# Ordering on the Vector engine between the shared key/value head-norm loop and the second layer's row scaling, in a raw-semaphore YOCO short-conv plus NSA kernel

A Trainium2 kernel in raw Bass, reviewed for correctness before it was run.

## The reference

~~~python
import math
import jax, jax.numpy as jnp
from jax import lax
import numpy as np
D_MODEL = 2048
BATCH = 1
SEQ = 256
DEPTH = 2
DEC_BATCH = 8
DEC_SEQ = 8
PAST_LEN = 2048
PAGE_SIZE = 128
N_A = DEPTH // 2
N_B = DEPTH - N_A
CONV_CH = D_MODEL
CONV_W = 3
N_HEADS = 16
N_KV = 4
GRP = N_HEADS // N_KV
HEAD_DIM = D_MODEL // N_HEADS
N_BRANCH = 3
BLK = 64
N_SEL = 16
WINDOW = 512
Q_BLK = 64
ROPE_THETA = 10000.0
EPS = 1e-6
NEG = -1e30
FORCE = 1e3
kernel_name = 'yoco_shortconv_nsa_step'
def rms_norm(x, g):
    xf = x.astype(jnp.float32)
    y = xf * lax.rsqrt(jnp.mean(xf * xf, axis=-1, keepdims=True) + EPS)
    return (y * g.astype(jnp.float32)).astype(x.dtype)
def rope(x, pos):
    half = x.shape[-1] // 2
    inv = ROPE_THETA ** (-jnp.arange(half, dtype=jnp.float32) / half)
    ang = pos.astype(jnp.float32)[:, None] * inv[None, :]
    shp = (pos.shape[0],) + (1,) * (x.ndim - 3) + (half,)
    c = jnp.cos(ang).reshape(shp)
    s = jnp.sin(ang).reshape(shp)
    xf = x.astype(jnp.float32)
    x1, x2 = xf[..., :half], xf[..., half:]
    return jnp.concatenate([x1 * c - x2 * s, x2 * c + x1 * s], axis=-1).astype(x.dtype)
def masked_softmax(s, mask):
    p = jax.nn.softmax(jnp.where(mask, s.astype(jnp.float32), NEG), axis=-1)
    return jnp.where(mask, p, 0.0)
def short_conv_layer(x, prev, g, w_in, w_conv, w_out):
    T = x.shape[1]
    u = rms_norm(x, g) @ w_in
    b_gate, c_gate, h, z = jnp.split(u, 4, axis=-1)
    c = c_gate * h
    cp = jnp.concatenate([prev.astype(c.dtype), c], axis=1)
    conv = w_conv[0] * cp[:, 0:T]
    for j in range(1, CONV_W):
        conv = conv + w_conv[j] * cp[:, j:j + T]
    y = jax.nn.silu(z) * (b_gate * conv)
    return x + y @ w_out, cp[:, T:]
def shared_kv(h, pos, g_kv, w_kv, g_k):
    B, T, _ = h.shape
    kv = (rms_norm(h, g_kv) @ w_kv).reshape(B, T, N_BRANCH, 2, N_KV, HEAD_DIM)
    k = rope(rms_norm(kv[:, :, :, 0], g_k[:, None, :]), pos)
    kv = jnp.stack([k, kv[:, :, :, 1]], axis=3)
    rows = kv[:, :, :2].reshape(B, T, 4, N_KV, HEAD_DIM)
    return rows, kv[:, :, 2]
def compress(rows, w_cmp):
    B, T = rows.shape[:2]
    nb = -(-T // BLK)
    rows = jnp.pad(rows, ((0, 0), (0, nb * BLK - T), (0, 0), (0, 0), (0, 0)))
    blocks = rows.reshape(B, nb, BLK, 2, N_KV, HEAD_DIM)
    kvc = jnp.einsum('bnlcgd,lcg->bncgd', blocks, w_cmp.astype(rows.dtype))
    blk_end = jnp.arange(nb, dtype=jnp.int32) * BLK + (BLK - 1)
    return kvc, blk_end
def nsa_branches(q, qpos, kvc, blk_end, gather_sel, kvw, kwpos):
    scale = HEAD_DIM ** -0.5
    s = jnp.einsum('bqgrd,bngd->bqgrn', q, kvc[:, :, 0]) * scale
    cmask = (blk_end[None, :] <= qpos[:, None])[None, :, None, None, :]
    p = masked_softmax(s, cmask)
    o_cmp = jnp.einsum('bqgrn,bngd->bqgrd', p.astype(q.dtype), kvc[:, :, 1])
    nb = kvc.shape[1]
    cur = (qpos // BLK)[None, :, None, None]
    j = jnp.arange(nb, dtype=jnp.int32)
    forced = ((j == 0) | (j == cur) | (j == cur - 1)).astype(jnp.float32)
    score = jnp.where(j <= cur, p.sum(axis=3) + FORCE * forced, NEG)
    _, idx = lax.top_k(score, min(N_SEL, nb))
    valid = idx <= cur
    ksv = gather_sel(idx)
    kpos = idx[..., None] * BLK + jnp.arange(BLK, dtype=jnp.int32)
    smask = valid[..., None] & (kpos <= qpos[None, :, None, None, None])
    s = jnp.einsum('bqgrd,bqgkld->bqgrkl', q, ksv[..., 0, :]) * scale
    Bq, Q, G, R = s.shape[:4]
    p = masked_softmax(s.reshape(Bq, Q, G, R, -1), smask.reshape(Bq, Q, G, 1, -1)).reshape(s.shape)
    o_sel = jnp.einsum('bqgrkl,bqgkld->bqgrd', p.astype(q.dtype), ksv[..., 1, :])
    s = jnp.einsum('bqgrd,bngd->bqgrn', q, kvw[:, :, 0]) * scale
    dpos = qpos[:, None] - kwpos[None, :]
    wmask = ((dpos >= 0) & (dpos < WINDOW) & (kwpos[None, :] >= 0))[None, :, None, None, :]
    p = masked_softmax(s, wmask)
    o_win = jnp.einsum('bqgrn,bngd->bqgrd', p.astype(q.dtype), kvw[:, :, 1])
    return jnp.stack([o_cmp, o_sel, o_win], axis=2)
def nsa_query(x, pos, g, w_qz, g_q):
    B, T, _ = x.shape
    HD = N_HEADS * HEAD_DIM
    u = rms_norm(x, g) @ w_qz
    q = rope(rms_norm(u[..., :HD].reshape(B, T, N_KV, GRP, HEAD_DIM), g_q), pos)
    z = jax.nn.silu(u[..., HD:4 * HD]).reshape(B, T, N_BRANCH, N_HEADS, HEAD_DIM)
    gate = jax.nn.sigmoid(u[..., 4 * HD:]).reshape(B, T, N_BRANCH, N_HEADS, 1)
    return q, z * gate
def nsa_out(x, o3, zg, w_out):
    B, T = x.shape[:2]
    o = (o3.reshape(B, T, N_BRANCH, N_HEADS, HEAD_DIM) * zg).sum(axis=2)
    return x + o.reshape(B, T, N_HEADS * HEAD_DIM) @ w_out
def prompt_forward(x, g_a, w_in_a, conv_w, w_out_a, g_kv, w_kv, g_k, w_cmp, g_b, w_qz, g_q, w_out_b):
    B, S, _ = x.shape
    pos = jnp.arange(S, dtype=jnp.int32)
    conv_states = []
    for layer in range(DEPTH):
        if layer < N_A:
            prev = jnp.zeros((B, CONV_W - 1, CONV_CH), x.dtype)
            x, st = short_conv_layer(x, prev, g_a[layer], w_in_a[layer], conv_w[layer], w_out_a[layer])
            conv_states.append(st)
            continue
        if layer == N_A:
            rows, win = shared_kv(x, pos, g_kv, w_kv, g_k)
            kvc, blk_end = compress(rows[:, :, 0:2], w_cmp)
            nb = kvc.shape[1]
            sel_blocks = rows[:, :, 2:4].reshape(B, nb, BLK, 2, N_KV, HEAD_DIM)
            win_pad = jnp.pad(win, ((0, 0), (WINDOW, 0), (0, 0), (0, 0), (0, 0)))
            n_qb = S // Q_BLK
            b_ids = jnp.repeat(jnp.arange(B, dtype=jnp.int32), n_qb)
            i_ids = jnp.tile(jnp.arange(n_qb, dtype=jnp.int32), B)
            gidx = jnp.arange(N_KV, dtype=jnp.int32)[None, None, :, None]
            def item(args):
                qi, b, i = args
                qpos = i * Q_BLK + jnp.arange(Q_BLK, dtype=jnp.int32)
                sel_b = sel_blocks[b]
                gather = lambda idx: sel_b[idx, :, :, gidx]
                kvw = lax.dynamic_slice_in_dim(win_pad[b], i * Q_BLK, WINDOW + Q_BLK, axis=0)[None]
                kwpos = i * Q_BLK - WINDOW + jnp.arange(WINDOW + Q_BLK, dtype=jnp.int32)
                return nsa_branches(qi[None], qpos, kvc[b][None], blk_end, gather, kvw, kwpos)[0]
        lb = layer - N_A
        q, zg = nsa_query(x, pos, g_b[lb], w_qz[lb], g_q[lb])
        q_items = q.reshape(B * n_qb, Q_BLK, N_KV, GRP, HEAD_DIM)
        o3 = lax.map(item, (q_items, b_ids, i_ids)).reshape(B, S, N_BRANCH, N_KV, GRP, HEAD_DIM)
        x = nsa_out(x, o3, zg, w_out_b[lb])
    win_state = win[:, S - min(WINDOW, S):]
    return x, jnp.stack(conv_states), rows, win_state
def sample_forward(x, state_conv, cache_kv, state_win, page_table, g_a, w_in_a, conv_w, w_out_a,
                   g_kv, w_kv, g_k, w_cmp, g_b, w_qz, g_q, w_out_b):
    Bd, T, _ = x.shape
    page = cache_kv.shape[1]
    past = page_table.shape[1] * page
    pos = past + jnp.arange(T, dtype=jnp.int32)
    conv_states = []
    for layer in range(DEPTH):
        if layer < N_A:
            x, st = short_conv_layer(x, state_conv[layer], g_a[layer], w_in_a[layer], conv_w[layer], w_out_a[layer])
            conv_states.append(st)
            continue
        if layer == N_A:
            rows, win = shared_kv(x, pos, g_kv, w_kv, g_k)
            past_cmp = cache_kv[page_table, :, 0:2].reshape(Bd, past, 2, N_KV, HEAD_DIM)
            kvc, blk_end = compress(jnp.concatenate([past_cmp.astype(rows.dtype), rows[:, :, 0:2]], axis=1), w_cmp)
            nb_past = past // BLK
            nb_new = kvc.shape[1] - nb_past
            bpp = page // BLK
            pool_blocks = cache_kv.reshape(cache_kv.shape[0], bpp, BLK, 4, N_KV, HEAD_DIM)
            new_sel = jnp.pad(rows[:, :, 2:4], ((0, 0), (0, nb_new * BLK - T), (0, 0), (0, 0), (0, 0)))
            new_sel = new_sel.reshape(Bd, nb_new, BLK, 2, N_KV, HEAD_DIM)
            bidx = jnp.arange(Bd, dtype=jnp.int32)[:, None, None, None]
            gidx = jnp.arange(N_KV, dtype=jnp.int32)[None, None, :, None]
            def gather(idx):
                jp = jnp.minimum(idx, nb_past - 1)
                phys = page_table[bidx, jp // bpp]
                old = pool_blocks[phys, jp % bpp, :, 2:4, gidx].astype(new_sel.dtype)
                new = new_sel[bidx, jnp.clip(idx - nb_past, 0, nb_new - 1), :, :, gidx]
                return jnp.where((idx >= nb_past)[..., None, None, None], new, old)
            kvw = jnp.concatenate([state_win.astype(win.dtype), win], axis=1)
            kwpos = past - state_win.shape[1] + jnp.arange(kvw.shape[1], dtype=jnp.int32)
        lb = layer - N_A
        q, zg = nsa_query(x, pos, g_b[lb], w_qz[lb], g_q[lb])
        o3 = nsa_branches(q, pos, kvc, blk_end, gather, kvw, kwpos)
        x = nsa_out(x, o3, zg, w_out_b[lb])
    win_state = kvw[:, kvw.shape[1] - min(WINDOW, kvw.shape[1]):]
    return x, jnp.stack(conv_states), rows, win_state
def setup_inputs(seed: int = 0) -> dict:
    key = jax.random.key(seed)
    ks = jax.random.split(key, 18)
    n_pages = PAST_LEN // PAGE_SIZE
    n_used = DEC_BATCH * n_pages
    n_pool = n_used + max(1, n_used // 4)
    win_buf = min(WINDOW, PAST_LEN)
    HD = N_HEADS * HEAD_DIM
    def nrm(k, shape, scale=1.0):
        return jax.random.normal(k, shape, jnp.float32) * scale
    return {
        'x_prompt': nrm(ks[0], (BATCH, SEQ, D_MODEL)),
        'x_sample': nrm(ks[1], (DEC_BATCH, DEC_SEQ, D_MODEL)),
        'state_conv': nrm(ks[2], (N_A, DEC_BATCH, CONV_W - 1, CONV_CH)),
        'cache_kv': nrm(ks[3], (n_pool, PAGE_SIZE, 4, N_KV, HEAD_DIM)),
        'state_win': nrm(ks[4], (DEC_BATCH, win_buf, 2, N_KV, HEAD_DIM)),
        'page_table': jax.random.permutation(ks[5], n_pool)[:n_used].reshape(DEC_BATCH, n_pages).astype(jnp.int32),
        'g_a': 1.0 + nrm(ks[6], (N_A, D_MODEL), 0.02),
        'w_in_a': nrm(ks[7], (N_A, D_MODEL, 4 * CONV_CH), D_MODEL ** -0.5),
        'conv_w': nrm(ks[8], (N_A, CONV_W, CONV_CH), CONV_W ** -0.5),
        'w_out_a': nrm(ks[9], (N_A, CONV_CH, D_MODEL), CONV_CH ** -0.5),
        'g_kv': 1.0 + nrm(ks[10], (D_MODEL,), 0.02),
        'w_kv': nrm(ks[11], (D_MODEL, N_BRANCH * 2 * N_KV * HEAD_DIM), D_MODEL ** -0.5),
        'g_k': 1.0 + nrm(ks[12], (N_BRANCH, HEAD_DIM), 0.02),
        'w_cmp': (1.0 + nrm(ks[13], (BLK, 2, N_KV), 0.1)) / BLK,
        'g_b': 1.0 + nrm(ks[14], (N_B, D_MODEL), 0.02),
        'w_qz': nrm(ks[15], (N_B, D_MODEL, 4 * HD + N_BRANCH * N_HEADS), D_MODEL ** -0.5),
        'g_q': 1.0 + nrm(ks[16], (N_B, HEAD_DIM), 0.02),
        'w_out_b': nrm(ks[17], (N_B, HD, D_MODEL), HD ** -0.5),
    }
def reference(x_prompt, x_sample, state_conv, cache_kv, state_win, page_table, g_a, w_in_a, conv_w,
              w_out_a, g_kv, w_kv, g_k, w_cmp, g_b, w_qz, g_q, w_out_b):
    y_prompt, conv_p, rows_p, win_p = prompt_forward(
        x_prompt, g_a, w_in_a, conv_w, w_out_a, g_kv, w_kv, g_k, w_cmp, g_b, w_qz, g_q, w_out_b)
    y_sample, conv_s, rows_s, win_s = sample_forward(
        x_sample, state_conv, cache_kv, state_win, page_table, g_a, w_in_a, conv_w, w_out_a,
        g_kv, w_kv, g_k, w_cmp, g_b, w_qz, g_q, w_out_b)
    return (y_prompt, y_sample, conv_p, conv_s, rows_p, rows_s, win_p, win_s)
_drawn_inputs = setup_inputs
def setup_inputs(seed=0):
    import zlib
    import numpy as np
    out = dict(_drawn_inputs(seed))
    spreads = {}
    factors = {'cache_kv': 3.613, 'g_kv': 2.858, 'g_k': 4.137, 'w_cmp': 8.0, 'g_b': 8.0, 'g_q': 8.0}
    for name, (base, spread) in spreads.items():
        noise = np.random.default_rng([zlib.crc32(name.encode()), seed]).standard_normal(out[name].shape)
        drawn = base * np.exp(spread * noise) if base else spread * noise
        out[name] = __import__('jax').numpy.asarray(drawn.astype(out[name].dtype))
    for name, factor in factors.items():
        out[name] = (out[name] * factor).astype(out[name].dtype)
    return out
~~~

## The kernel before

This version failed with a data race:

~~~text
RaceCondition: Single-core race (core 0)
WRITE(big) without proper synchronization with prior op READ(big) which is DVE instruction #424, but this WRITE is only synchronized with DVE instructions through #423.
Prior Instruction I-8409 : DVE TensorTensor wait:S[dchain]>=R[DVE_tmp_8406] out=[dt.float32@big_set+11920:[[30720, 128], [1, 640]]] in=[dt.float32@big_set+24336:[[30720, 128], [1, 640]], dt.float32@big_set+22416:[[30720, 128], [1, 640]]] op=AluOpType.add  update:S[rope_out]++1
Current Instruction I-8444 : DVE TensorScalarPtr out=[dt.float32@big_set+22416:[[30720, 128], [1, 320]]] in=[dt.float32@big_set+26240:[[30720, 128], [1, 320]], dt.float32@vecT_set+34:[[100, 128], [1, 1]], dt.float32@big_set+25280:[[30720, 128], [1, 320]]] op0=AluOpType.mult reverse0=False op1=AluOpType.mult reverse1=False apply_transpose=False is_tensor_scalar_addr=False is_scalar_tensor_tensor=True is_tensor_tensor_scan=False negate_second_output=False 
~~~

Parts that the change does not touch are left out, as marked.

~~~python
from contextlib import ExitStack
import numpy as np
import concourse.bass as bass
import concourse.mybir as mybir
F32 = mybir.dt.float32
FR = mybir.dt.float32r
BF16 = mybir.dt.bfloat16
I32 = mybir.dt.int32
ACT = mybir.ActivationFunctionType
ALU = mybir.AluOpType
AX = mybir.AxisListType
P = 128
D = 2048
KT = D // P
NP = 256
B, T = 8, 8
NS = B * T
NT = NP + NS
H, G = 16, 4
R = H // G
HD = 128
PAST, PAGE, BLK, WIN = 2048, 128, 64, 512
N_SEL = 16
NPG = PAST // PAGE
NBK = PAST // BLK
PBK = NP // BLK
MID = NBK - 2
KEEP = N_SEL - 3
EPS = 1e-6
NEG = -1e30
SCALE = HD ** -0.5
UNIT = 256
GATES = 3 * H
WS = 4
WSZ = KT // 4 * UNIT
GK = 2
GSZ = GK * UNIT
GPS = WSZ // GSZ
HS = 4
HALF = KT // 2 // GK
ZS = 2
CS = 2
CPG = 4
TPP = CPG * PAGE // P
GPSQ = NPG // CPG
VS = 4
VSZ = 2 * G * HD
TOK = ((0, P), (P, P), (NP, NS))
# ... lines 49 to 61 left out
T_USES = ([("keys", c, g) for c in range(2) for g in range(G)] + [("probs_win", 0, 0)]
# ... lines 63 to 65 left out
NTU = len(T_USES)
assert NTU % 2 == 0
CHUNKS = 1 + PAST // 512
NSU = CHUNKS + 4
NMU = 12
KEY_USE = (0, 2, 6, 8, 10)
VWIN_USE, VSEL_USE, V_USES = 4, 12, 20
def build(nc, ins, consts, outs, scratch):
# ... lines 74 to 77 left out
    with ExitStack() as ctx:
        def sem(name):
            return ctx.enter_context(nc.semaphore(name))
        ps = ctx.enter_context(nc.psum_tensor("ps", [P, 8, 512], F32))
        def sb(name, *shape, dt=F32):
            return ctx.enter_context(nc.sbuf_tensor(name, [P, *shape], dt))
# ... lines 84 to 96 left out
        WRING = 7168
# ... lines 98 to 101 left out
        BIG = 30720
# ... lines 103 to 119 left out
        VLO = WSZ + 2048
        assert ZS * GSZ <= WSZ and VLO + VS * VSZ <= WRING and VLO + VSZ >= WS * WSZ
        vslot = [wring[:, VLO + s * VSZ:VLO + (s + 1) * VSZ].rearrange("p (k c) -> p k c", k=2) for s in range(VS)]
        XLO = BIG - KT * NT
# ... lines 124 to 135 left out
        HEADS = tmp.at
# ... lines 137 to 162 left out
        LATE = main.at
        KTb = main.take(G, 512)
        Pp = KTb.rearrange("p g k -> p (g k)")[:, 0:4 * 384].rearrange("p (a q) -> p a q", a=4)
        S = main.take(WIN + NS + PAST + NS)
        PT = [main.take(4, P) for _ in range(2)]
# ... lines 168 to 191 left out
        WN, SL, SN = WIN, WIN + NS, WIN + NS + PAST
        KT_BANKS, VT_BANKS = (7, 3, 2), (0, 1, 6)
# ... lines 194 to 211 left out
        cs_store, x1_store, kv_store, wcopy = (sem(n) for n in ("cs_store", "x1_store", "kv_store", "wcopy"))
        sqr_out, hs_full, hv_out, hsd_out, rope_out, kcp_out = (sem(n) for n in (
            "sqr_out", "hs_full", "hv_out", "hsd_out", "rope_out", "kcp_out"))
        kt_full, kt_out, vt_out = sem("kt_full"), sem("kt_out"), sem("vt_out")
        pc_full, pc_out, pv_full, pv_out, vts_out = (sem(n) for n in ("pc_full", "pc_out", "pv_full", "pv_out", "vts_out"))
# ... lines 217 to 228 left out
        U_MIX, U_KV, U_QUERY, U_OUT = 64, 80, 104, 120
        G_Z = U_OUT * HALF
        ZG = 3 * KT // GK
        G_OUT = G_Z + B * ZG
        HDALL = H * HD
# ... lines 234 to 259 left out
        NORM_A, MIXED, NORM_KV, NORM_B, GATED = range(1, 6)
        RAWS = (NORM_A, NORM_KV, NORM_B)
# ... lines 262 to 269 left out
        N_CONSTS = 14 + P // (BLK // TPP)
# ... lines 271 to 398 left out
        def _(pool):
# ... lines 400 to 410 left out
            pool.sem_inc(y_free, 2)
            for count in (zc_used, b_used, kc_out, vc_out, vt_out, zu_free, m_full, kcp_out, kt_full, h_used, y_out, rope_out):
                pool.sem_inc(count, 1)
            nc.gpsimd.memset(w2[:], 0.0).then_inc(w2_zero, 1)
# ... lines 415 to 446 left out
            for n in range(HS):
                zsplit(0, n)
            pool.wait_ge(rope_out, 15)
            pool.wait_ge(vts_out, 2)
            pool.wait_ge(pv_out, 1)
# ... lines 452 to 469 left out
        def _(pe):
# ... lines 471 to 559 left out
            with pe.Fori(0, 3) as i:
                for n in range(8):
# ... lines 562 to 583 left out
                    if n == 7:
                        pe.wait_ge(rope_out, i * 2 + 2 + 1)
                        for tt, (t0, nt) in enumerate(TOK):
                            for g in range(G):
# ... lines 588 to 740 left out
                                  pcK[:, bass.ds(i // 2, 1), :].rearrange("p o n -> p (o n)"))
                last.then_inc(m_full, 1)
                pe.wait_ge(sel_ready, i + 1)
                for c in range(5):
                    bank = t_bank(c == 4)
                    if c < 4:
                        for p in range(4):
                            last = tr(ps[:, bank, p * P:(p + 1) * P], S[:, SL + (4 * c + p) * P:SL + (4 * c + p + 1) * P])
                    else:
                        last = tr(ps[0:NS, bank, 0:P], S[:, SN:SN + NS])
                    last.then_inc(t_full, 1)
                    if c == 0:
                        m_bank(9)
                    if c >= 1:
                        t_emptied("probs_sel", c - 1, 0)
                        pv(VSEL_USE + 2 * (c - 1), PT[(c - 1) % 2], c == 1)
                t_emptied("probs_new", 0, 0)
                pv_new(0)
                for c, (kt, qt) in enumerate(((0, 0), (0, 1), (1, 1))):
                    pe.wait_ge(pp_ready, i * 3 + qt + 1)
                    bank = t_bank()
                    for a in range(4):
                        last = tr(ps[:, bank, a * P:(a + 1) * P], Sp[:, qt, a, kt * P:(kt + 1) * P])
                    last.then_inc(t_full, 1)
                pe.wait_ge(pp_ready, i * 3 + 3)
                bank = t_bank()
                for t in range(2):
                    for qt in range(2):
                        last = tr(ps[0:PBK, bank, (t * 2 + qt) * P:(t * 2 + qt + 1) * P], pcs[:, qt * 2 + t, :])
                last.then_inc(t_full, 1)
                for br in range(2):
                    m_bank(10 + br)
                    if br == 0:
                        for c in range(3):
                            t_emptied("prompt", c, 0)
                    for t in range(2):
                        a = 2 * t + br
                        mm(ps[:, 7, t * NP:(t + 1) * NP], vst[:, br, 0, :], Pp[:, a, 0:NP], stop=False, skip_group_check=True)
                        last = mm(ps[:, 7, t * NP + P:(t + 1) * NP], vst[:, br, 1, :], Pp[:, a, NP:NP + P], start=False, skip_group_check=True)
                    last.then_inc(m_full, 1)
                m_bank(12)
                t_emptied("prompt_cmp", 0, 0)
                for t in range(2):
                    last = mm(ps[:, 7, t * NP:(t + 1) * NP], pvst[0:PBK, :], pcTp[0:PBK, t, :])
                last.then_inc(m_full, 1)
                assert t_at[0] == NTU
            pe.wait_ge(m_free, B * NMU + 1)
            with pe.Fori(0, 2) as i:
                for n in range(8):
                    u, half = n // 2, n % 2
                    if half == 0:
                        pe.wait_ge(y_free, i * 4 + u + 1)
                    for g in range(HALF):
                        split_wait(i * 32 + (G_OUT + n * HALF + g))
                        if u == 0 and g % 2 == 0:
                            pe.wait_ge(hn_out, 4 * (GATED - 1) + 2 * half + g // 2 + 1)
                        for tt, (t0, nt) in enumerate(TOK):
                            for k in range(GK):
                                h = half * 8 + g * GK + k
                                last = products(ps[0:nt, 3 * (u % 2) + tt, 0:UNIT],
                                                (hn_hi[:, h, t0:t0 + nt], hn_lo[:, h, t0:t0 + nt]),
                                                granule(g, k, slice(0, UNIT)), h == 0, False)
                        last.then_inc(w_used, 1)
                    if half == 1:
                        pe.wait_ge(xst_out, i * 4 + u + 1)
                        for tt, (t0, nt) in enumerate(TOK):
                            for j in range(2):
                                last = mm(ps[0:nt, 3 * (u % 2) + tt, j * P:(j + 1) * P], xst[u % 2][:, j, t0:t0 + nt], ident[:],
                                          start=False, stop=True, skip_group_check=True)
                        last.then_inc(y_full, 1)
        @block.vector
        def _(dve):
            v = nc.vector
            link = Chain(dve, dchain)
            v.memset(cpad[:, :, 0:2], 0.0)
            for kt in range(0, KT, 2):
                dve.wait_ge(tp_full, kt + 1)
                v.tensor_copy(xT[:, kt, :], ps[:, kt % 8, 0:NT]).then_inc(tpd_free, 1)
            dve.wait_ge(consts_in, 16 * N_CONSTS)
            dve.wait_ge(w2_zero, 1)
            for n, lo in enumerate((0, BLK)):
                v.tensor_copy(w2[lo:lo + BLK, :, :, n].rearrange("p c g -> p (c g)"), csb[lo:lo + BLK, 0, 0:2 * G]).then_inc(w2_done, 1)
            v.tensor_copy(tri[:], trif).then_inc(consts_used, 1)
            dve.wait_ge(vec_full, 1)
            v.tensor_copy(vecT[:], ps[:, 0, 0:100]).then_inc(vec_out, 1)
            dve.wait_ge(vec_full, 2)
            v.tensor_copy(stT.rearrange("p k c -> p (k c)"), ps[:, 1, 0:2 * B * KT]).then_inc(vec_out, 1)
            def rest(q, n, src):
                dve.wait_ge(hn_hid, 4 * (n - 1) + q + 1)
                for d, x in src(q):
                    ins = v.tensor_tensor(hn_lo[d], x, as_f32(hn_hi[d]), ALU.subtract)
                ins.then_inc(hn_out, 1)
            def scale_rows(n, gcol, buf):
                for q in range(4):
                    nq = len(buf)
                    if q >= nq:
                        rest(q - nq, n, normed(buf))
                        dve.wait_ge(hn_out, 4 * (n - 1) + q - nq + 1)
                    for kt in range(4 * q, 4 * q + 4):
                        ins = v.scalar_tensor_tensor(out=buf[q % nq][:, kt % 4, :], in0=xT[:, kt, :],
                                                     scalar=vecT[:, gcol + kt:gcol + kt + 1], in1=rstd, op0=ALU.mult, op1=ALU.mult)
                    ins.then_inc(hn_raw, 1)
                for q in range(4 - nq, 4):
                    rest(q, n, normed(buf))
            def norm(n, bank, gcol, filling):
                dve.wait_ge(sq_out, n)
                v.tensor_reduce(ssum, xsq.rearrange("p k t -> p t k"), AX.X, ALU.add).then_inc(sum_out, 1)
                dve.wait_ge(sum_full, n)
                v.tensor_scalar(rstd, ps[:, bank, 0:NT], 1.0 / D, EPS, ALU.mult, ALU.add).then_inc(var_out, 1)
                dve.wait_ge(sd_out, n)
                link(v.reciprocal(rstd, rstd))
                scale_rows(filling, gcol, hnf)
            norm(1, 2, 0, NORM_A)
            with dve.Fori(0, B) as i:
                link.enter(i, 14)
                def group(q):
                    pages = pg[q % CS]
                    dve.wait_ge(pg_full[q % CS], i * (16 * CPG * GPSQ // CS) + 16 * CPG * (q // CS + 1))
                    x = pages.rearrange("p t (c d) -> p (t c) d", d=HD)
                    link(v.tensor_tensor(x, x, wc[:].rearrange("p t c -> p (t c)").unsqueeze(2).to_broadcast([P, TPP * 2 * G, HD]), ALU.mult))
                    link(v.tensor_tensor(pages[:, 0:2], pages[:, 0:2], pages[:, 2:4], ALU.add))
                    v.tensor_tensor(pages[:, 0], pages[:, 0], pages[:, 1], ALU.add).then_inc(pg_summed, 1)
                group(0)
                group(1)
                done = lambda u: dve.wait_ge(w_used, (i * 8 + (1 + 2 * u + 2)) * HALF)
                done(1)
                dve.wait_ge(c_out, i + 1)
                v.tensor_tensor(cpad[:, :, 2:], csb[:, :, 0:NP], ps[:, 2:4, 0:NP], ALU.mult)
                for t in range(2):
                    ins = v.tensor_tensor(spad[:, t, :, 2:], csb[:, t, NP:NT].rearrange("p (b s) -> p b s", b=B),
                                          ps[:, 2 + t, NP:NT].rearrange("p (b s) -> p b s", b=B), ALU.mult)
                ins.then_inc(h_used, 1)
                for t in range(2):
                    ins = v.tensor_copy(spad[:, t, :, 0:2], stT[:, bass.ds(i * 2 + t, 1), :].rearrange("p o (b w) -> p (o b) w", w=2))
                link(ins)
                v.tensor_copy(cso[:, bass.ds(i * 2, 2), 0:2], cpad[:, :, NP:NP + 2])
                for t in range(2):
                    v.tensor_copy(cso[:, bass.ds(i * 2 + t, 1), 2:].rearrange("p o (b w) -> p (o b) w", w=2), spad[:, t, :, T:T + 2])
                for w in range(3):
                    for t in range(2):
                        tap = vecT[:, bass.ds(i * 2 + (48 + w * KT + t), 1)]
                        for o, a in ((bc[:, t, 0:NP], cpad[:, t, w:w + NP]),
                                     (bc[:, t, NP:NT].rearrange("p (b s) -> p b s", b=B), spad[:, t, :, w:w + T])):
                            if w == 0:
                                ins = v.tensor_scalar(o, a, tap, None, ALU.mult)
                            else:
                                ins = v.scalar_tensor_tensor(out=o, in0=a, scalar=tap, in1=o, op0=ALU.mult, op1=ALU.add)
                    link(ins)
                group(2)
                done(2)
                dve.wait_ge(e_out, i + 1)
                link(v.tensor_scalar(ez, ez, 1.0, None, ALU.add))
                link(v.reciprocal(ez, ez))
                ins = v.tensor_tensor(ez, ez, ps[:, 0:2, 0:NT], ALU.mult)
                ins.then_inc(zc_used, 1)
                group(3)
                done(3)
                ins = v.tensor_tensor(bc, bc, ps[:, 2:4, 0:NT], ALU.mult)
                ins.then_inc(b_used, 1)
                dve.wait_ge(b_used, i + 1 + 1)
                dve.wait_ge(zc_used, i + 1 + 1)
                v.tensor_tensor(yT[:, bass.ds(i * 2, 2), :], bc, ez, ALU.mult).then_inc(y_out, 1)
                dve.wait_ge(pg_used, i * GPSQ + (CS + GPSQ))
                v.tensor_copy(kcT[:, bass.ds(i, 1)].rearrange("p o g n -> p (o g n)"), ps[:, 6, 0:G * NBK]).then_inc(kc_out, 1)
            link.leave(B)
            for q in range(4):
                rest(q, MIXED, mixed)
            with dve.Fori(0, 2) as i:
                for u in range(4):
                    dve.wait_ge(w_used, (i * 8 + (1 + U_MIX + 2 * u + 2)) * HALF)
                    x = xT[:, bass.ds(i * 8 + 2 * u, 2), :]
                    v.tensor_tensor(x, x, ps[:, 2 * (u % 2):2 * (u % 2) + 2, 0:NT], ALU.add).then_inc(x1_out, 1)
            norm(2, 4, KT, NORM_KV)
            def head_norm(q, gain, outs_, before):
                dve.wait_ge(hs_full, q + 1)
                v.tensor_scalar(rs, ps[:, 4:6, 0:NT], 1.0 / HD, EPS, ALU.mult, ALU.add).then_inc(hv_out, 1)
                dve.wait_ge(hsd_out, q + 1)
                link(v.reciprocal(rs, rs))
                link(v.scalar_tensor_tensor(out=kn, in0=raw, scalar=gain, in1=rs, op0=ALU.mult, op1=ALU.mult))
                two = lambda a: a.unsqueeze(1).to_broadcast([a.shape[0], 2, NT])
                v.tensor_tensor(ra, kn, two(cosT[:]), ALU.mult)
                v.tensor_tensor(sq[0:64], kn[64:128], two(sinT[64:128]), ALU.mult)
                link(v.tensor_tensor(sq[64:128], kn[0:64], two(sinT[0:64]), ALU.mult))
                before()
                for o, sel in outs_[:-1]:
                    v.tensor_tensor(o, sel(ra), sel(sq), ALU.add)
                o, sel = outs_[-1]
                v.tensor_tensor(o, sel(ra), sel(sq), ALU.add).then_inc(rope_out, 1)
            with dve.Fori(0, 3) as i:
                link.enter(i, 6)
                for gp in range(2):
                    def before(gp=gp):
                        if gp == 0:
                            dve.wait_ge(kcp_out, i + 1)
                            dve.wait_ge(kt_full, i * 3 + 1)
                    head_norm(i * 2 + gp, vecT[:, bass.ds(i + 96, 1)], [(kro[:, 2 * gp:2 * gp + 2, :], lambda a: a)], before)
                dve.wait_ge(w_used, (i * 8 + (1 + U_KV + 8)) * HALF)
                for tt, (t0, nt) in enumerate(TOK):
                    v.tensor_copy(vto[0:nt, bass.ds(i, 1), tt, :].rearrange("p o c -> p (o c)"), ps[0:nt, VT_BANKS[tt], :]).then_inc(vt_out, 1)
            link.leave(3)
            scale_rows(NORM_B, 2 * KT, hnf_b)
            dve.wait_ge(pc_full, 1)
            v.tensor_copy(pcK.rearrange("p g n -> p (g n)"), ps[:, 6, 0:G * PBK]).then_inc(pc_out, 1)
            v.tensor_copy(pcvT[:].rearrange("p g n -> p (g n)"), ps[:, 7, 0:G * PBK]).then_inc(pc_out, 1)
            with dve.Fori(0, 2) as i:
                link.enter(i, 12)
                for u in range(4):
                    h = i * 8 + 2 * u
                    outs_ = [(qP[:, bass.ds(h, 2), :], lambda a: a[:, :, 0:NP])]
                    for t in range(2):
                        outs_.append((qS[:, :, bass.ds((h + t) * T, T)],
                                      lambda a, t=t: a[:, t, NP:NT].rearrange("p (b s) -> p b s", b=B)))
                    head_norm(i * 4 + 6 + u, vecT[:, 99:100], outs_, lambda: None)
            link.leave(2)
            dve.wait_ge(wg_out, 1)
            v.tensor_tensor(wg_lo, wgt, as_f32(wg_hi), ALU.subtract).then_inc(wg_out, 1)
            dve.wait_ge(pv_full, 1)
            v.tensor_copy(pcV.rearrange("p g d -> p (g d)")[0:PBK], ps[0:PBK, 6, :]).then_inc(pv_out, 1)
            dve.wait_ge(ge_out, 1)
            v.tensor_scalar(gd[0:GATES], gd[0:GATES], 1.0, None, ALU.add).then_inc(gd_out, 1)
            dve.wait_ge(gates_out, 16)
            dve.wait_ge(kv_store, 16 * 12)
            dve.wait_ge(x1_store, 16)
            dve.wait_ge(vts_out, 2)
            PER_MAIN = 24
            with dve.Fori(0, B) as i:
                link.enter(i, PER_MAIN)
                st = lambda a, n=1: stat[:, a:a + n]
                def m_copy(n, out, in_):
                    dve.wait_ge(m_full, i * NMU + n + 1)
                    v.tensor_copy(out, in_).then_inc(m_free, 1)
                    dve.wait_ge(m_free, i * NMU + n + 1)
                def negmax(a, src):
                    link(v.tensor_reduce(st(a), src, AX.X, ALU.max, negate=True))
                    return v.tensor_scalar(st(a), st(a), SCALE, None, ALU.mult)
                def normalise(a, probs):
                    link(v.reciprocal(st(a + 2), st(a + 1)))
                    return v.tensor_scalar(probs, probs, st(a + 2), None, ALU.mult)
                def evens(lo, hi):
                    for n in range(lo, hi):
                        if n % 2 == 0:
                            empty_t(dve, v.tensor_copy, n, i)
                def z_unit(u):
                    dve.wait_ge(ze_out, i * 3 + u + 1)
                    dve.wait_ge(gb_full[u % 2], (i * 32 + 16 * (u // 2 + 1)) if u % 2 == 0 else i * 16 + 16)
                    v.scalar_tensor_tensor(out=ezm, in0=ezm, scalar=1.0, in1=gbc[u % 2], op0=ALU.add, op1=ALU.mult).then_inc(gb_used, 1)
                    dve.wait_ge(gb_used, i * 3 + u + 1)
                    link(v.reciprocal(ezm, ezm))
                    bank = 2 * (u % 2)
                    v.tensor_tensor(zgP[:, u], ezm[:, :, 0:NP], ps[:, bank:bank + 2, 0:NP], ALU.mult)
                    v.tensor_tensor(zS[:, u, bass.ds(i * 2, 2), :], ezm[:, :, NP:NT], ps[:, bank:bank + 2, NP:NT], ALU.mult).then_inc(zu_free, 1)
                def s_wait(n):
                    dve.wait_ge(s_full, i * NSU + n + 1)
                def sel_scores(c):
                    s_wait(c)
                    lo = 8 * (c - 1)
                    v.tensor_tensor(S[:, SL + lo * BLK:SL + (lo + 8) * BLK].rearrange("p (n l) -> p n l", l=BLK),
                                    ps[:, 6, :].rearrange("p (n l) -> p n l", l=BLK),
                                    bmask[:, lo:lo + 8].unsqueeze(2).to_broadcast([P, 8, BLK]), ALU.add).then_inc(s_free, 1)
                evens(0, 1)
                m_copy(1, msb, ps[:, 7, 0:192])
                nm = newmask[:, bass.ds(i, 1), :].rearrange("p o s -> p (o s)")
                v.tensor_tensor(S[:, WN:WN + NS], msb[:, 64:128], nm, ALU.add)
                v.tensor_tensor(S[:, SN:SN + NS], msb[:, 128:192], nm, ALU.add)
                negmax(0, msb[:, 0:NBK]).then_inc(cexp_in, 1)
                dve.wait_ge(cexp_out, i + 1)
                normalise(0, pcm).then_inc(p_ready, 1)
                m_copy(2, psc, ps[:, 7, 0:NBK])
                evens(1, 3)
                m_copy(3, vcb[0:NBK], ps[0:NBK, 7, :])
                m_copy(4, pcT[0:NBK], ps[0:NBK, 7, 0:P])
                s_wait(0)
                v.tensor_tensor(S[:, 0:T], ps[:, 6, 0:T], winmask[:], ALU.add)
                v.tensor_copy(S[:, T:WIN], ps[:, 6, T:WIN]).then_inc(s_free, 1)
                dve.wait_ge(s_free, i * NSU + 2)
                m_copy(5, oS[:, 0, bass.ds(i, 1), :].rearrange("p o c -> p (o c)"), ps[:, 7, 0:H * T])
                negmax(3, S[:, 0:WIN + NS]).then_inc(wexp_in, 1)
                evens(3, 5)
                s_i = psc[:, 1:1 + MID].unsqueeze(1).to_broadcast([P, MID, MID])
                s_j = psc[:, 1:1 + MID].unsqueeze(2).to_broadcast([P, MID, MID])
                v.tensor_tensor(gt, s_i, s_j, ALU.is_gt)
                link(v.tensor_tensor(eq, s_i, s_j, ALU.is_equal))
                link(v.tensor_tensor(eq, eq, tri[:], ALU.mult))
                link(v.tensor_tensor(gt, gt, eq, ALU.add))
                v.memset(bmask[:, 0:1], 0.0)
                v.memset(bmask[:, NBK - 1:NBK], 0.0)
                link(v.tensor_reduce(bmask[:, 1:1 + MID], gt, AX.X, ALU.add))
                link(v.tensor_scalar(bmask[:, 1:1 + MID], bmask[:, 1:1 + MID], float(KEEP), NEG, ALU.is_ge, ALU.mult))
                dve.wait_ge(wexp_out, i + 1)
                normalise(3, S[:, 0:WIN + NS]).then_inc(w_ready, 1)
                evens(5, 8)
                sel_scores(1)
                evens(8, 9)
                m_copy(6, PTn[0:NS, 1, :], ps[0:NS, 7, 0:P])
                m_copy(7, oS[:, 2, bass.ds(i, 1), :].rearrange("p o c -> p (o c)"), ps[:, 7, 0:H * T])
                z_unit(0)
                evens(9, 13)
                sel_scores(2)
                evens(13, 17)
                sel_scores(3)
                z_unit(1)
                evens(17, 21)
                sel_scores(4)
                dve.wait_ge(s_free, i * NSU + CHUNKS + 1)
                negmax(6, S[:, SL:]).then_inc(sexp_in, 1)
                def prompt_scores(qt, t):
                    s_wait(CHUNKS + 2 * qt + t)
                    bank = ps[:, 6, :].rearrange("p (a k) -> p a k", a=2)
                    if qt:
                        v.tensor_copy(Sp[:, qt, 2 * t:2 * t + 2, 0:P], bank[:, :, 0:P])
                    v.tensor_tensor(Sp[:, qt, 2 * t:2 * t + 2, qt * P:(qt + 1) * P], bank[:, :, qt * P:(qt + 1) * P],
                                    causal[:].unsqueeze(1).to_broadcast([P, 2, P]), ALU.add).then_inc(s_free, 1)
                def prompt_max(qt):
                    dve.wait_ge(s_free, i * NSU + CHUNKS + 2 * qt + 3)
                    link(v.tensor_reduce(st(16 + 4 * qt, 4), Sp[:, qt, :, 0:(qt + 1) * P], AX.X, ALU.max, negate=True))
                    v.tensor_scalar(st(16 + 4 * qt, 4), st(16 + 4 * qt, 4), SCALE, None, ALU.mult).then_inc(pexp_in, 1)
                def prompt_scale(qt):
                    dve.wait_ge(pexp_out, i * 3 + qt + 1)
                    link(v.reciprocal(st(32 + 4 * qt, 4), st(24 + 4 * qt, 4)))
                    a = Sp[:, qt, :, 0:(qt + 1) * P]
                    v.tensor_tensor(a, a, st(32 + 4 * qt, 4).unsqueeze(2).to_broadcast([P, 4, (qt + 1) * P]), ALU.mult).then_inc(pp_ready, 1)
                prompt_scores(0, 0)
                prompt_scores(0, 1)
                prompt_max(0)
                dve.wait_ge(sexp_out, i + 1)
                normalise(6, S[:, SL:]).then_inc(sel_ready, 1)
                prompt_scores(1, 0)
                prompt_scores(1, 1)
                prompt_max(1)
                prompt_scale(0)
                z_unit(2)
                dve.wait_ge(m_full, i * NMU + 8 + 1)
                four = lambda a: a.unsqueeze(2).to_broadcast([P, 4, PBK])
                mask = lambda a: a[:].unsqueeze(2).to_broadcast([P, 2, 2, PBK])
                pcs4 = pcs.rearrange("p (q t) n -> p q t n", t=2)
                v.tensor_tensor(pcs4, ps[:, 7, 0:4 * PBK].rearrange("p (q t n) -> p q t n", q=2, t=2), mask(pcmask), ALU.add).then_inc(m_free, 1)
                dve.wait_ge(m_free, i * NMU + 9)
                link(v.tensor_reduce(st(40, 4), pcs, AX.X, ALU.max))
                v.tensor_tensor(pcs, pcs, four(st(40, 4)), ALU.subtract).then_inc(pexp_in, 1)
                prompt_scale(1)
                dve.wait_ge(pexp_out, i * 3 + 3)
                link(v.tensor_reduce(st(44, 4), pcs, AX.X, ALU.add))
                link(v.reciprocal(st(48, 4), st(44, 4)))
                link(v.tensor_tensor(pcs, pcs, four(st(48, 4)), ALU.mult))
                v.tensor_tensor(pcs4, pcs4, mask(pckeep), ALU.mult).then_inc(pp_ready, 1)
                evens(21, 26)
                m_copy(9, oS[:, 1, bass.ds(i, 1), :].rearrange("p o c -> p (o c)"), ps[:, 7, 0:H * T])
                evens(26, NTU)
                o = qP[:, bass.ds(i * 2, 2), :]
                for n, br in ((10, 1), (11, 2), (12, 0)):
                    dve.wait_ge(m_full, i * NMU + n + 1)
                    pso = ps[:, 7, :].rearrange("p (t q) -> p t q", t=2)
                    v.tensor_tensor(o if n == 10 else otmp, zgP[:, br], pso, ALU.mult).then_inc(m_free, 1)
                    dve.wait_ge(m_free, i * NMU + n + 1)
                    if n > 10:
                        link(v.tensor_tensor(o, o, otmp, ALU.add))
            link.leave(B)
            bht = lambda a: a.rearrange("p b (h s) -> p b h s", s=T)
            hbt = lambda a: a.rearrange("p h (b s) -> p b h s", s=T)
            dve.wait_ge(m_full, B * NMU + 1)
            for br in range(3):
                ins = None
                for b in range(B):
                    o3 = hbt(oTs if br == 0 else oadd)[:, b]
                    ins = v.tensor_tensor(o3, bht(oS[:, br])[:, b], hbt(zS[:, br])[:, b], ALU.mult)
                link(ins)
                if br == 1:
                    link(v.tensor_tensor(oTs, oTs, oadd, ALU.add))
            v.tensor_tensor(oTs, oTs, oadd, ALU.add).then_inc(ots_out, 1)
            dve.wait_ge(ots_out, 1)
            for q in range(4):
                rest(q, GATED, gated)
        @block.scalar
        def _(act):
            s = nc.scalar
            link = Chain(act, achain)
            for kt in range(1, KT, 2):
                act.wait_ge(tp_full, kt + 1)
                s.copy(xT[:, kt, :], ps[:, kt % 8, 0:NT]).then_inc(tpa_free, 1)
            def lead_w(i, before, lo, hi):
                for g in range(lo, hi):
                    if g % GPS == 0:
                        act.wait_ge(w_full[g // GPS % WS], i * (16 * 32 // (WS * GPS)) + 16 * ((before + g) // (WS * GPS) + 1))
                    act.wait_ge(w_used, i * 32 + (before + g + 1))
                    s.copy(w_hi[:, g % HS], slot[g // GPS % WS][:, g % GPS * GK:(g % GPS + 1) * GK, :]).then_inc(hi_out, 1)
            def lead(n, src, ready=True):
                for q in range(4):
                    if not ready:
                        act.wait_ge(hn_raw, 4 * RAWS.index(n) + q + 1)
                    for d, x in src(q):
                        ins = s.copy(hn_hi[d], x)
                    ins.then_inc(hn_hid, 1)
            def norm(n):
                s.activation(xsq, xT, ACT.Square).then_inc(sq_out, 1)
                if n == 1:
                    lead_w(0, 0, 0, HS)
                act.wait_ge(var_out, n)
                s.activation(rstd, rstd, ACT.Sqrt).then_inc(sd_out, 1)
            act.wait_ge(tpd_free, 8)
            act.wait_ge(tpa_free, 8)
            act.wait_ge(vec_out, 2)
# ... lines 1142 to 1173 left out
            def squares(q, use, bank):
                act.wait_ge(w_used, use * HALF)
                act.wait_ge(rope_out, q + 1)
                s.copy(raw, ps[:, bank:bank + 2, 0:NT])
                s.activation(sq, ps[:, bank:bank + 2, 0:NT], ACT.Square).then_inc(sqr_out, 1)
# ... lines 1179 to 1226 left out
            act.wait_ge(g_full, 1)
            act.wait_ge(rope_out, 15)
            s.activation(gd[0:GATES], ps[0:GATES, 0, 0:NT], ACT.Exp, scale=-1.0).then_inc(ge_out, 1)
            act.wait_ge(gd_out, 1)
# ... lines 1231 to 1281 left out
_INS = ['x_prompt', 'x_sample', 'state_conv', 'cache_kv', 'state_win', 'page_table', 'g_a', 'w_in_a', 'conv_w', 'w_out_a',
        'g_kv', 'w_kv', 'g_k', 'w_cmp', 'g_b', 'w_qz', 'g_q', 'w_out_b']
_OUTS = [(1, NP, D), (B, T, D), (1, 1, 2, D), (1, B, 2, D), (1, NP, 4, G, HD), (B, T, 4, G, HD), (1, NP, 2, G, HD),
         (B, WIN, 2, G, HD)]
def tables():
# ... lines 1287 to 1289 left out
    pos = np.concatenate([np.arange(NP), np.tile(PAST + np.arange(T), B)]).astype(f)
# ... lines 1291 to 1298 left out
    return {
# ... lines 1300 to 1304 left out
        "cosT": np.tile(np.cos(ang), (2, 1)).astype(f),
# ... lines 1306 to 1308 left out
        "tri": np.tile((j[None] < j[:, None]).astype(f)[None], (P, 1, 1)),
# ... lines 1310 to 1312 left out
def kernel(**inputs):
# ... lines 1314 to 1317 left out
    for name in _INS:
        a = np.ascontiguousarray(inputs[name])
        arrays[f"in_{name}"] = a
        ins.append(nc.dram_tensor(f"in_{name}", a.shape, mybir.dt.from_np(a.dtype), kind="ExternalInput").ap())
    consts = {}
    for name, a in tables().items():
        arrays[f"table_{name}"] = a
        consts[name] = nc.dram_tensor(f"table_{name}", a.shape, F32, kind="ExternalInput").ap()
    outs = [nc.dram_tensor(f"out_{n}", shape, F32, kind="ExternalOutput").ap() for n, shape in enumerate(_OUTS)]
    scratch = [nc.dram_tensor("gates", (GATES, NT), F32, kind="Internal").ap(),
               nc.dram_tensor("x1", (P, KT * NT), F32, kind="Internal").ap()]
# ... lines 1329 to 1332 left out
~~~

## The change

The key/value loop leaves its rotary temporary `sq` in a part of `big` that the query-side normalised rows `hnf_b` then reuse. The change makes the Vector engine wait for the completion of the last rotary add before `scale_rows(NORM_B, 2 * KT, hnf_b)` writes there. It uses the existing `rope_out` semaphore, which that add already increments, so no new semaphore or instruction is needed on any other engine.

~~~diff
--- before.py
+++ after.py
@@ -937,8 +937,9 @@
                 dve.wait_ge(w_used, (i * 8 + (1 + U_KV + 8)) * HALF)
                 for tt, (t0, nt) in enumerate(TOK):
                     v.tensor_copy(vto[0:nt, bass.ds(i, 1), tt, :].rearrange("p o c -> p (o c)"), ps[0:nt, VT_BANKS[tt], :]).then_inc(vt_out, 1)
             link.leave(3)
+            dve.wait_ge(rope_out, 7)
             scale_rows(NORM_B, 2 * KT, hnf_b)
             dve.wait_ge(pc_full, 1)
             v.tensor_copy(pcK.rearrange("p g n -> p (g n)"), ps[:, 6, 0:G * PBK]).then_inc(pc_out, 1)
             v.tensor_copy(pcvT[:].rearrange("p g n -> p (g n)"), ps[:, 7, 0:G * PBK]).then_inc(pc_out, 1)
~~~

## The check

The check is the build for the chip, then a run in the instruction-level simulator with its race detector on. The run must end, and the outputs must be finite and agree with the reference within bounds. The ways it can end:

A. it passes
B. a data race: two accesses to the same memory (SBUF, PSUM or DRAM) that nothing orders, a PSUM bank conflict among them
C. a semaphore race: a wait that different increments can meet, or an increment or clear that is not ordered with a wait and can change what the wait sees
D. deadlock or hang: instructions wait on each other for ever, whether the build finds the cycle, the simulator stops, or the run times out
E. NaN or inf turns up in an output or on the way
F. wrong values: finite, but they differ from the reference by more than the check allows
G. a read of memory that was never written or still holds another tile's data, or an access out of bounds
H. the build refuses the kernel: no space, an operand or instruction that the hardware rules do not allow, or a check of the builder such as low-precision accumulation
I. the chip stops the program with an error

## The review, before the run

**The reported conflict.** The earlier access is the last rotary add of the key/value loop. It reads `sq` at 22416 and `ra` at 24336, 640 words each. The later access writes 22416 with `xT` at 26240. Since `XLO` = 30720 - 5120 = 25600, that is `kt` = 2, so `hnf_b[0]` starts at 21776. The writes for `kt` 0 and 1 cover 21776 to 22416, below `sq`, which is why `kt` = 2 was reported first.

The last `link` before that add covers the second `sq` write, DVE #423. Nothing covered #424: `w_used` is incremented before PE reaches its own `rope_out` wait, and `vt_out` is not waited on here.

**Is 7 the right number?** The pool adds 1 to `rope_out` at the start. Each `head_norm` adds 1 on its last output, and the loop runs 3 trips of 2, so the total is 1 + 6 = 7. The query loop adds 8, giving the 15 that the pool and ScalarE wait for. The value 7 needs every increment so far, and no later increment can occur before DVE passes the wait. No other set of increments can satisfy it.

**Deadlock.** The wait depends on the pool's opening increment and on DVE instructions already issued. No other engine has to move, so it closes no cycle.

**Other users of the region.**
- `rs`: ScalarE's Sqrt is covered by `hsd_out`, and the DVE readers are covered by `link`.
- `raw` and `sq` written by ScalarE: covered by `sqr_out`, then PE, then `hs_full`.
- PE's read of `sq`: covered by `hs_full`.
- The three `vto` copies remain unwaited at this point, but they touch PSUM and `vto`, with no visible overlap with `hnf_b`. `vt_out` is available to order later PSUM reuse.

**Inside `scale_rows`.** If `hnf_b` has two buffers, they end at 21776 + 2560 = 24336, exactly where `ra` starts. Reuse of a buffer waits for `hn_hid` and then `hn_out` at 4*3 + q - nq + 1. The prior total is 12, so the first such wait is 13. `hn_raw` starts at 8 for this norm, which matches `RAWS.index`.

**Handing the region back.** ScalarE's query `squares` writes `raw` and `sq` after `w_used`. That needs PE products, which need all of this norm's `hn_out`, so every `hnf_b` reader has finished. Its `rope_out` wait of 7 alone would not be enough, but `w_used` is.

**`hn_hi` and `hn_lo` overwrite.** DVE waited for (16 + 1 + 80 + 8) * HALF on the last trip, so the key/value products are finished. ScalarE inherits that order through `hn_raw`.

**Later stages, which the failing run never reached.**
- Chain counts: the query loop has 4 x 3 = 12 links. The main loop has 3 + 3 + 3 + 5 + 2 + 2 + 4 + 2 = 24. Both match `link.enter`.
- `pp_ready` and `pexp_in` count 3 per trip, in the order PE and the waits expect.
- Statistic columns 16-19, 20-23, 24-31, 32-39 and 40-51 do not collide.
- `otmp`, `oadd`, `ezm` and `bmask` are rewritten only after a link or semaphore wait covers their earlier DVE use.
- In PSUM bank 7, the second `t` group starts after the first has finished accumulating, so its bit clear is harmless. This agrees with the Trainium skill's PSUM page on zero regions.

**Least trust.** The weakest place is just after `link.leave(2)`. The last query rotary add again has no direct wait before `wg_lo` and `pcV` are written. This is safe only if those buffers lie outside `ra` and `sq`. `gd` is protected because ScalarE waits for `rope_out` 15 before `ge_out`. The allocations are not visible, but no `rope_out` wait guards the load of `wgt`, which suggests the gate weights lie outside `ra` and `sq`. The overlays after `LATE` are similarly only partly checkable.

The numerics and shapes are untouched by the change.

Chances: A 0.53, B 0.25, C 0.03, D 0.05, E 0.02, F 0.06, G 0.03, H 0.02, I 0.01.

Forecast: A

## The result

The version passed the check.

## Why

The pair of runs decides the main point. The earlier version stopped on the race printed above, the only difference is `dve.wait_ge(rope_out, 7)`, and the version with that line passed.

**The overlap.** The report's prior access is the rotary add, which reads 640 words at 24336 (`ra`) and 640 at 22416 (`sq`). The later access writes 320 words at 22416 and reads `xT` at 26240. `XLO` is 30720 - 16 * 320 = 25600, so this is `kt` = 2, and the scalar column `vecT_set+34` = 32 + 2 agrees. `hnf_b[0]` therefore begins at 21776, and its `kt` 2 and 3 rows cover exactly `sq`.

**Why the old code left it open.** The last `link` in `head_norm` is on `sq[64:128]`. The report says the write is synchronized only through #423, so the add after that link, #424, is uncovered. That add signals `rope_out`, which the Vector engine did not wait on here. The `w_used` wait in between did not supply the order, as the report shows.

**Why 7 is exact.** The pool adds 1 through `pool.sem_inc(count, 1)`. The key/value loop adds 3 * 2 = 6. The next increment belongs to the query loop, which the Vector engine reaches only after this wait. At 7 every rotary add of the loop has completed, and no other set of increments can meet the wait.

The neighbouring values show how narrow this is (both not run):
- 6 counts the adds and forgets the pool's opening increment. The fifth add would meet it, and the reported race would remain.
- 8 needs a query-loop add. In code order the Vector engine waits before `scale_rows`, and the add that would bring 8 comes after it on the same engine. The Vector engine would wait on itself for ever.

**No new cycle.** The wait depends on the pool's opening increment and on Vector instructions already issued. `pe.wait_ge(rope_out, i * 2 + 2 + 1)` reaches the same 7 on the last trip, and a Vector wait does not consume the count.

**Inside and after `scale_rows`.** Reuse of a row buffer waits on `hn_out` at `4 * (n - 1) + q - nq + 1`. With `n` = 4 and two buffers the first such wait is 13, after 12 from the three earlier stages (`NORM_A`, `MIXED` and `NORM_KV`). The next user of `raw` and `sq` is ScalarE's `squares`, whose `act.wait_ge(rope_out, q + 1)` is already met at 7 for the first query unit. By the review's argument, `act.wait_ge(w_used, use * HALF)` is what keeps it off rows still being read, because the query products need this norm's `hn_out`.

**Later stages.** The link counts match their declarations: 14, 6, 12 and 24. The Vector code after this `scale_rows` lay beyond the earlier stop, so only the passing run covers it.

**What the evidence does not settle.** The pass does not say which wait orders the query loop's last rotary add against the writes to `wg_lo` and `pcV`, or whether those buffers overlap `ra` and `sq` at all. The number of `hnf_b` buffers and the layout behind `LATE` are in lines left out. The margin of the outputs against the bounds is not shown.

## On a chip

The pass rests on the simulator's ordering rules and timing; no chip run is shown, so speed, real DMA timing and the rounding of the chip's ScalarE tables stay open. The Trainium skill's page "VectorE: DVE Perf Modes" says the DRAIN between Vector instructions does not make a same-engine read-after-write safe. It gives no measurement for the write-after-read that was reported here, so whether the old code would have gone wrong on silicon is not known.

## The review in hindsight

The forecast of A was right. The deciding step was to rebuild the region from the report's addresses (`kt` = 2, `hnf_b[0]` at 21776) and then to count the semaphore: "the total is 1 + 6 = 7". Counting the pool's opening increment and noting that no later increment can arrive before the wait closed the race, the semaphore and the deadlock questions together.

The review also checked the hand-back of the region to ScalarE and saw that a `rope_out` value of 7 alone would not protect it there. That is the right second question for a reused buffer.

The place it trusted least, after `link.leave(2)`, raised no error in the passing run; its argument from the missing `rope_out` guard on `wgt` is an inference about allocations in lines left out. One point stayed loose: "`vt_out` is available to order later PSUM reuse" names a semaphore without quoting the wait that uses it. That did not affect the forecast.

## What to carry to other kernels

When a buffer is laid over a loop's temporaries, find the last instruction that reads each temporary and check that the new writer is ordered after it, by a wait on that instruction's own signal, by another wait that implies its completion, or by an explicit drain. A chain wait taken one instruction earlier does not cover it, even on the same engine, as the race report shows. Count the wait's value from every source, opening increments included, and check that no other set of increments can meet it and that it needs no work that comes after the wait.
